# A change to a kernel

A Trainium2 kernel in raw Bass. Each change is traced through the code before it is run; then its result is given, and at the end why.

## The inputs

From the reference program:

~~~python
D_MODEL = 1024
BATCH = 1
SEQ = 512
DEPTH = 1
CHUNK = 64
Q_BLOCK = 128
HEAD_DIM = 64
H_DIFF = 4
H_FOX = 6
H_CHUNK = 6
N_PREV_CHUNKS = 8
REL_CLIP = 128
D_FF = 2816
CONV_WIDTH = 3
PLE_DIM = 256
EPS = 1e-6
NEG_INF = -1e30
W_DIFF = H_DIFF * HEAD_DIM
W_FOX = H_FOX * HEAD_DIM
W_CHUNK = H_CHUNK * HEAD_DIM
MIX_WIDTH = W_DIFF + W_FOX + W_CHUNK
IN_SIZES = (W_DIFF,) * 5 + (W_FOX,) * 3 + (H_FOX,) + (W_CHUNK,) * 3
IN_COLS = sum(IN_SIZES)
IN_SPLITS = tuple(int(c) for c in np.cumsum(IN_SIZES)[:-1])
ALIBI_SLOPES = tuple(2.0 ** (-8.0 * (h + 1) / H_DIFF) for h in range(H_DIFF))
SSD_EXPAND = 2
D_SSD = SSD_EXPAND * D_MODEL
SSD_HEADDIM = 64
SSD_HEADS = D_SSD // SSD_HEADDIM
SSD_GROUPS = 8
SSD_STATE = 128
SSD_CONV = 4
SSD_CHUNK = 128
D_XBC = D_SSD + 2 * SSD_GROUPS * SSD_STATE
POOL_WINDOWS = (2, 4, 8, 16)
POOL_GROUPS = len(POOL_WINDOWS)
D_POOL = D_MODEL
POOL_GDIM = D_POOL // POOL_GROUPS
N_BRANCHES = 2
N_EXPERTS = 64
TOP_K = 8
N_EXPERT_GROUPS = 8
def setup_inputs(seed=0):
    out = dict(first_inputs(seed))
    for name, value in second_inputs(seed + 1).items():
        if name != "x":
            out[name + "_2"] = value
    return out
def setup_inputs(seed=0):
    import zlib
    import numpy as np
    out = dict(_drawn_inputs(seed))
    spreads = {}
    factors = {'rel_bias': 3.892,
     'ln_ple': 3.96,
     'norm_mix_g_2': 6.093,
     'conv_b_2': 48.312,
     'D_skip_2': 64.0,
     'ssd_norm_g_2': 51.416,
     'pool_scale_2': 20.559,
     'final_norm_g_2': 7.783,
     'conv_b': 3.03,
     'norm_ffn_g_2': 8.0,
     'router_bias_2': 8.0}
    for name, (base, spread) in spreads.items():
        noise = np.random.default_rng([zlib.crc32(name.encode()), seed]).standard_normal(out[name].shape)
        drawn = base * np.exp(spread * noise) if base else spread * noise
        out[name] = __import__('jax').numpy.asarray(drawn.astype(out[name].dtype))
    for name, factor in factors.items():
        out[name] = (out[name] * factor).astype(out[name].dtype)
    return out
~~~

## The kernel

This version passes the check below. Parts that the changes do not touch are left out, as marked.

~~~python
import math
from contextlib import ExitStack
import concourse.bass as bass
from concourse import mybir
P = 128
T = 512
D = 1024
KD = D // P
TT = T // P
HD = 64
N_DIFF, N_FOX, N_CHUNK = 4, 6, 6
HEADS = N_DIFF + N_FOX + N_CHUNK
FF = 2816
FT = FF // P
# ... lines 15 to 21 left out
E = 64
# ... lines 23 to 27 left out
COLUMN_SIZES = [
# ... lines 29 to 32 left out
    ("norm_ffn", KD), ("router_bias", E), ("final_norm", KD),
]
SHAPE_SIZES = [("ident", P), ("ones_d", P), ("ones_g", P), ("ones_h", P), ("tri", P), ("ones", P),
# ... lines 36 to 39 left out
    at, found = 0, {}
# ... lines 41 to 56 left out
def two_blocks(nc, A, out_T, u_rows, y_rows):
# ... lines 58 to 63 left out
    with ctx:
# ... lines 65 to 67 left out
        def S(name):
            if name not in sems:
                sems[name] = ctx.enter_context(nc.semaphore(name))
            return sems[name]
# ... lines 72 to 76 left out
        hn = sb("hn", [P, KD, T])
        sq_at = nc.sbuf_base
        sq = sb("sq", [P, 4, T])
# ... lines 80 to 86 left out
        banks = [ctx.enter_context(nc.psum_tensor(f"bank{i}", [P, 512], f32)) for i in range(8)]
# ... lines 88 to 104 left out
        def col(name, i=0, n=1):
            return cols[:, COLS[name][0] + i:COLS[name][0] + i + n]
# ... lines 107 to 109 left out
        ident, ones, tri = const("ident"), const("ones"), const("tri")
# ... lines 111 to 143 left out
        def pt_slot(u):
            return sq[:, u % 8, :] if u % 8 < 4 else att["pt2"][:, u % 8 - 4, :]
# ... lines 146 to 174 left out
        ssd["th"] = sq[:, 2:4, :]
        late = lay(dtk["end"], gs=(16, T), tmp=(2, T), y_sq=(4, T))
        Y_SQ, Y_INV = late["y_sq"], sq[:, 2:4, :]
# ... lines 178 to 197 left out
        moe = lay(0, gu=(4, 2 * KD * FE), dn=(4, 2 * D))
        moe.update(lay(4 * KD * FE, ut=(TT, D), choice=(TT, TOP, E), prod=(TT, TOP, E)))
# ... lines 200 to 204 left out
        moe.update(lay(moe["end"], ssg=(2, FE), sup=(2, FE), shid=(2, FE), shT=(2, 2 * P), sc=(TT, E), ch=(TT, E), mk=(TT, E),
                       left=(TT, E), sel=(TT, E), start=(TT, E), best=(TT, E), gone=(TT, 4, EG), nb=(E,), bend=(E,),
# ... lines 207 to 210 left out
        moe["X"] = hn[:, 0:4, :].rearrange("p (a b) n -> p a (b n)", a=2)
        moe["xT"] = hn[:, 4:8, :].rearrange("p (a b) n -> p a (b n)", a=2)
        moe["y"] = moe["sy"] = sq.rearrange("p (a b) n -> p a (b n)", a=2)
# ... lines 214 to 217 left out
        PLAN_COLS, _ = places([(name, 1) for name in ("lane", "pos", "free", "pairs", "minus", "half", "back", "expert", "last",
                                                      "new", "first", "needed", "key", "fourth", "fourths", "runs")] +
                              [("bstart", E), ("junk", E), ("order", P), ("in1", TT * TOP), ("in2", TT * TOP),
                               ("in3", TT * TOP), ("at", TT * TOP)])
        def pcol(name):
            at, width = PLAN_COLS[name]
            return inv_flat[:, at:at + width]
        PLAN_ROWS, plan_rows = places([("expert", P), ("lane", P), ("free", P), ("needed", MAX_BLOCKS), ("runs", 1),
                                       ("pairs", 1)])
# ... lines 227 to 233 stand in the diff
        LAST_INV = sq[:, :, 0:P]
        u32, i32 = mybir.dt.uint32, mybir.dt.int32
        def ints(name, n, dt):
            return ctx.enter_context(nc.sbuf_tensor(name, [P, n], dt))
        gix = ints("gix", TT * 8, u32)
        eix = ints("eix", TT * TOP, u32)
# ... lines 240 to 304 left out
        for half in range(2):
# ... lines 306 to 320 left out
        for half in range(2):
# ... lines 322 to 328 left out
        for half in range(2):
# ... lines 330 to 360 left out
        for half in range(2):
# ... lines 362 to 364 left out
        for half in range(2):
            add_panel(one(A["w_out_2"], 0, KD, 512 * half, 512 * half + 512), S("product"), PRODUCTS["wo2"] + 4 * half + 4,
                      2 - half, [br_panel + 3] if half == 0 else None)
        router_panel = add_panel(one(A["w_router"], 0, KD, 0, E), S("product"), PRODUCTS["router"] + 1, 0)
# ... lines 369 to 428 left out
        def s_freed(i):
            g, j = divmod(i, 6)
# ... lines 431 to 442 left out
        for v in range(STEPS):
            pair, qt = divmod(v, TT)
# ... lines 445 to 466 left out
        def _(sp):
# ... lines 468 to 484 left out
            def run(m):
                return (sp.value_load(plan[0:1, bass.ds(m + PLAN["expert"], 1)], min_val=0, max_val=E - 1),
# ... lines 487 to 529 left out
            for tt in range(TT):
                for half, (done, value) in enumerate((("norm_out", KD * NORM_OUT["n6"]), ("half_out", 0))):
                    sp.wait_ge(S(done), value + tt + 1)
                    sp.dma_start(out_T[4 * half * P:4 * (half + 1) * P, tt * P:(tt + 1) * P].rearrange("(k p) n -> p k n", p=P),
                                 hn[:, 4 * half:4 * half + 4, tt * P:(tt + 1) * P]).then_inc(S("stored"), 16)
            sp.wait_ge(S("stored"), 16 * 2 * TT)
        @block.gpsimd
        def _(pool_eng):
# ... lines 538 to 604 left out
            pool_eng.wait_ge(S("act_made"), ACT_MADE["g2_row"])
# ... lines 606 to 668 left out
        def _(pe):
# ... lines 670 to 726 left out
            def norm_spread(name):
                pe.wait_ge(S("norm_inv"), NORMS[name] + 1)
                for tt in range(TT):
                    ins = nc.tensor.matmul(banks[NORM][:, tt * P:(tt + 1) * P], NORM_INV[:, tt:tt + 1].to_broadcast([P, P]),
                                           ident, start=True, stop=True)
# ... lines 732 to 745 left out
            for t, (kind, pn, c, width) in enumerate(Z_GROUPS[:FORGET]):
# ... lines 747 to 752 left out
                if kind == "v":
                    now = slice(c * P, (c + 1) * P)
# ... lines 755 to 767 left out
            def late_part(t, k0, k1):
                kind, pn, c, width = Z_GROUPS[t]
                high, low = z_weights(pn, "high"), z_weights(pn, "low")
                now = slice(c * P, (c + 1) * P)
# ... lines 772 to 964 left out
            pe.wait_ge(S("act_made"), ACT_MADE["dtp_done"])
            pe.wait_ge(S("dtp_sums"), 1)
            for c in range(TT):
                ins = nc.tensor.transpose(banks[6][:, 96 * c:96 * c + 96], dtk["dtp"][0:96, c * P:(c + 1) * P],
                                          ident[0:96, 0:96])
# ... lines 970 to 996 left out
            pe.wait_ge(S("act_made"), ACT_MADE["tok_done"])
# ... lines 998 to 1010 left out
            for g in range(SG):
                s = g % 2
                pe.wait_ge(S("xbc_done"), 4 * g + 4)
                for c in range(TT):
                    n = TT * g + c
                    now = slice(c * P, (c + 1) * P)
                    if n >= 1:
                        pe.wait_ge(S("xtok_done"), n)
                    for i in range(2):
                        nc.tensor.transpose(banks[2][:, i * P:(i + 1) * P], ssd["xs"][:, 2 * s + i, now], ident)
                    nc.tensor.transpose(banks[2][:, 2 * P:3 * P], ssd["B"][:, s, now], ident)\
# ... lines 1022 to 1024 left out
                    nc.tensor.matmul(banks[3][:, 0:P], ssd["B"][:, s, now], ssd["C"][:, s, now], start=True,
# ... lines 1026 to 1028 left out
                    for j in range(HPG):
                        hd = HPG * g + j
                        ins = nc.tensor.matmul(banks[4][:, j * P:(j + 1) * P],
                                               CUM_PICK[2 * SH:4 * SH, hd:hd + 1].to_broadcast([2 * SH, P]),
                                               cum_parts[2 * SH:4 * SH, now], start=True, stop=True)
# ... lines 1034 to 1041 left out
                    for j in range(HPG):
                        out = banks[5 + j // 2][HD * (j % 2):HD * (j % 2) + HD, now]
# ... lines 1044 to 1112 left out
            for half in range(2):
                pe.wait_ge(S("h_done"), 3 * KD + half + 2)
                for i in range(4):
                    k = 5 * KD + 4 * half + i
                    ins = nc.tensor.matmul(banks[1 + half][:, i * P:(i + 1) * P], mod[:, k:k + 1].to_broadcast([P, P]), ident,
                                           start=True, stop=True)
            ins.then_inc(S("pe_made"), 1)
            norm_sums("n5", ("sum", 6, 7))
            norm_spread("n5")
            panel_here(pe, router_panel)
# ... lines 1123 to 1135 stand in the diff
                    bank = banks[4 + (2 * tt + half) % 4]
                    if tt >= 2:
                        pe.wait_ge(S("ut_done"), 2 * (tt - 2) + half + 1)
                    for q in range(4):
                        ins = nc.tensor.transpose(bank[:, q * P:(q + 1) * P], hn[:, 4 * half + q, tt * P:(tt + 1) * P],
                                                  ident)
                    ins.then_inc(S("ut_ready"), 1)
            def shared_up(tt):
                if tt >= 2:
                    pe.wait_ge(S("sh_up"), tt - 1)
                product(banks[tt % 2][:, :], lambda k: hn[:, k, tt * P:(tt + 1) * P], lambda k: moe["sgu"][:, k, :],
                        KD).then_inc(S("sh_gu"), 1)
            def shared_transposes(tt):
                pe.wait_ge(S("sh_hid"), tt + 1)
                if tt == 0:
                    pe.wait_ge(S("act_made"), ACT_MADE["sc_done"])
                if tt >= 1:
                    pe.wait_ge(S("sh_hT"), tt)
                for f in range(2):
                    ins = nc.tensor.transpose(banks[2][:, f * P:(f + 1) * P],
                                              moe["shid"][:, tt % 2, f * P:(f + 1) * P], ident)
# ... lines 1157 to 1159 left out
            def shared_down(tt):
                pe.wait_ge(S("h_done"), 4 * KD)
                for half in range(2):
# ... lines 1163 to 1166 left out
                    for q in range(4):
                        nc.tensor.matmul(banks[4 + (2 * tt + half) % 4][:, q * P:(q + 1) * P],
                                         h[:, 4 * half + q, tt * P:(tt + 1) * P], ident, start=q == 0, stop=False)
# ... lines 1170 to 1176 left out
            def counts():
                pe.wait_ge(S("selected"), 1)
                sel = moe["sel"].rearrange("p t e -> p (t e)")
                nc.tensor.matmul(banks[3][:, 0:TT * E], const("before"), sel, start=True, stop=False)
                for back in range(1, TT):
                    nc.tensor.matmul(banks[3][:, back * E:TT * E], ones, sel[:, 0:(TT - back) * E], start=False,
                                     stop=back == TT - 1)
                for tt in range(TT):
                    ins = nc.tensor.matmul(banks[3][:, TT * E:(TT + 1) * E], ones, moe["sel"][:, tt, :], start=tt == 0,
# ... lines 1186 to 1190 left out
            def plan_in_rows():
# ... lines 1192 to 1195 left out
                nc.tensor.matmul(banks[3][0:1, PLAN["needed"]:PLAN["runs"]], pcol("needed"),
                                 ident.rearrange("p (i c) -> p i c", c=2)[:, :, 1], start=True, stop=True)\
                  .then_inc(S("up_through"), 1)
                nc.tensor.matmul(banks[3][0:1, PLAN["runs"]:PLAN["pairs"]], pcol("new"), ones[:, 0:1], start=True,
                                 stop=True).then_inc(S("pe_made"), 1)
# ... lines 1201 to 1229 left out
            def block_transposes(b, p, gathers, half):
                if half == 0:
                    pe.wait_ge(S(f"x_gathered{p}"), gathers * 16)
                for q in range(4):
                    c = (4 * half + q) * P
                    ins = nc.tensor.transpose(banks[half][:, q * P:(q + 1) * P], moe["X"][:, p, c:c + P], ident)
# ... lines 1236 to 1253 left out
            def hidden_transposes(b, p):
                pe.wait_ge(S("moe_hid"), b + 1)
                for f in range(2):
                    ins = nc.tensor.transpose(banks[4][:, f * P:(f + 1) * P],
                                              moe["hid"][:, p, :].rearrange("p (r f) -> p f r", f=2)[:, f, :], ident)
# ... lines 1259 to 1299 left out
        def _(act):
# ... lines 1301 to 1303 left out
            def z_high_part(pn):
                if pn < len(Z_PANELS):
# ... lines 1306 to 1308 left out
                    nc.scalar.activation(z_weights(pn, "high"), z_weights(pn, "whole"), ACT.Copy)\
                      .then_inc(S("w_high"), 1)
            def squares(name, ready, k0=0, k1=KD):
                for k in range(k0, k1):
# ... lines 1313 to 1315 left out
                    nc.scalar.activation(sq[:, k % 4, :], h[:, k, :], ACT.Square).then_inc(S("norm_sq"), 1)
# ... lines 1317 to 1322 left out
            def shifted(name, first):
                for k in range(KD):
                    act.wait_ge(S("norm_mul"), KD * (NORMS[name] - NORMS["n4"]) + k + 1)
                    nc.scalar.activation(hn[:, k, :], hn[:, k, :], ACT.Identity,
# ... lines 1327 to 1332 left out
            def rounded_tiles(name, out):
                for k in range(KD):
                    act.wait_ge(S("norm_out"), KD * NORM_OUT[name] + k + 1)
                    nc.scalar.activation(out[:, k, :], hn[:, k, :], ACT.Copy).then_inc(S("x_high"), 1)
# ... lines 1337 to 1340 left out
            nc.scalar.activation(LAM_EXP, LAM_DOT, ACT.Exp).then_inc(S("act_made"), 1)
# ... lines 1342 to 1350 left out
            for t, (kind, pn, c, width) in enumerate(Z_GROUPS[:FORGET]):
# ... lines 1352 to 1355 left out
                if kind == "qk":
                    if j >= 4:
                        act.wait_ge(S("qk_sum"), j - 3)
                    nc.scalar.activation(sq[:, j % 4, :], bank[:, :], ACT.Square).then_inc(S("qk_sq"), 1)
# ... lines 1360 to 1364 left out
                nc.scalar.activation(att["V"][:, c, v0:v0 + width], bank[:, 0:width], ACT.Copy)\
# ... lines 1366 to 1369 left out
            nc.scalar.activation(fgt["x"][0:N_FOX, :], banks[FORGET_BANK][0:N_FOX, :], ACT.Identity,
                                 bias=col("fgate")[0:N_FOX, :]).then_inc(S("v_done"), 1)
# ... lines 1372 to 1378 left out
            nc.scalar.activation(fgt["l"][0:N_FOX, :], fgt["l"][0:N_FOX, :], ACT.Ln, bias=1.0)\
              .then_inc(S("act_made"), 1)
            def late_v_copied(v):
# ... lines 1382 to 1384 left out
                nc.scalar.activation(att["V"][:, c, v0:v0 + width], banks[LATE_V_BANK][:, 0:width], ACT.Copy)\
# ... lines 1386 to 1393 left out
            def transposed(u):
# ... lines 1395 to 1400 left out
                nc.scalar.activation(pt_slot(u)[:, 0:W], banks[4 + u % 2][:, 0:W], ACT.Copy).then_inc(S("pt_done"), 1)
            def heads_out(pair):
                act.wait_ge(S("o_ready"), TT * pair + TT)
                nc.scalar.activation(hn[:, pair, :], banks[6 + pair % 2][:, :], ACT.Copy).then_inc(S("o_done"), 1)
# ... lines 1405 to 1411 left out
            def round_heads(pair):
                act.wait_ge(*((S("qk_done"), N_QK + pair + 1) if pair < N_DIFF // 2 else (S("o_done"), pair + 1)))
                nc.scalar.activation(wo_x_high[:, pair, :], hn[:, pair, :], ACT.Copy).then_inc(S("x_high"), 1)
            for v in range(STEPS + 4):
# ... lines 1416 to 1430 left out
                if v == 11:
                    act.wait_ge(S("o_done"), N_DIFF // 2)
                    for i in range(2):
                        nc.scalar.activation(inv[:, i, :], hn[:, i, :], ACT.Square).then_inc(S("qk_sq"), 1)
# ... lines 1435 to 1440 left out
            def high_part(pair):
# ... lines 1442 to 1444 left out
                nc.scalar.activation(up_high(pair), up_columns(pair, slot(up_panels[pair // 2], 512)), ACT.Copy)\
# ... lines 1446 to 1456 left out
            nc.scalar.activation(C_ACT, col("c", 0, KD), ACT.Silu).then_inc(S("act_made"), 1)
# ... lines 1458 to 1463 left out
            for p in range(FT):
                for part in range(2):
# ... lines 1466 to 1469 left out
                    ch = FT * part + p
                    nc.scalar.activation(ffn["cv"][:, i % 6, :], banks[i % 6][:, :], ACT.Identity,
                                         scale=col("conv_w", 2 * 2 * FT + ch), bias=col("conv_b", ch))\
# ... lines 1473 to 1477 left out
            def unit_high(j):
# ... lines 1479 to 1481 left out
                nc.scalar.activation(unit_weights(j, "high"), unit_weights(j, "whole"), ACT.Copy)\
                  .then_inc(S("w_high"), 1)
            def hidden_parts(k0, k1):
                for k in range(k0, k1):
                    act.wait_ge(S("hid_done"), FT)
                    nc.scalar.activation(hidden_high(k), ffn["hid"][:, k, :], ACT.Copy).then_inc(S("hid_high"), 1)
# ... lines 1488 to 1501 left out
            for t in range(KD):
# ... lines 1503 to 1507 left out
                nc.scalar.activation(ple["gt"][:, t % 2, :], banks[2 * (t % 3)][:, :], ACT.Sigmoid)\
# ... lines 1509 to 1512 left out
            def in2_high_part(u):
# ... lines 1514 to 1516 left out
                nc.scalar.activation(in2_part(u, "high"), in2_part(u, "whole"), ACT.Copy).then_inc(S("w_high"), 1)
# ... lines 1518 to 1520 left out
            for k in range(KD):
                act.wait_ge(S("norm_mul"), KD if k == KD - 1 else k + 1)
                nc.scalar.activation(in2_x[k][:, :], hn[:, k, :], ACT.Identity, bias=mod[:, k:k + 1]).then_inc(S("x_high"), 1)
            nc.scalar.activation(EXP_A, col("A_log")[0:SH, :], ACT.Exp).then_inc(S("act_made"), 1)
            act.wait_ge(S("product"), PRODUCTS["x"] + 1)
            nc.scalar.activation(pool["raw"][0:SH, :], banks[0][0:SH, :], ACT.Identity,
                                 bias=col("dt_bias")[0:SH, :]).then_inc(S("x_copied"), 1)
# ... lines 1528 to 1533 left out
            nc.scalar.activation(pool["ab"][0:SH, :], pool["l"][0:SH, :], ACT.Ln, bias=1.0)\
              .then_inc(S("act_made"), 1)
            act.wait_ge(S("pads"), 2)
            for i in range(1, 9):
# ... lines 1538 to 1540 left out
                nc.scalar.activation(pool["x"][:, (i - 1) % 2, PAD:PAD + T], banks[i % 6][:, :], ACT.Copy)\
# ... lines 1542 to 1545 left out
            nc.scalar.activation(dtk["dtp"][2 * SH:3 * SH, :], pool["a"][0:SH, :], ACT.Exp, scale=-1.0)\
              .then_inc(S("act_made"), 1)
            act.wait_ge(S("pe_made"), PE_MADE["tok_ready"])
            act.wait_ge(S("dtp_sums"), 3)
            nc.scalar.activation(cum_parts[2 * SH:3 * SH, :], cum_high[0:SH, :].bitcast(f32), ACT.Copy)
            nc.scalar.activation(dtk["tok"], banks[6][:, 0:TT * 96].rearrange("p (c n) -> p c n", n=96),
                                 ACT.Copy).then_inc(S("act_made"), 1)
            for t in range(KD):
                act.wait_ge(S("product"), PRODUCTS["pool"] + t + 1)
                act.wait_ge(S("product"), PRODUCTS["pool"] + 2 * (t // 2) + 2)
                nc.scalar.activation(mix["pooled"][:, t, :], banks[t % 6][:, :], ACT.Copy,
                                     scale=col("pool_scale", t)).then_inc(S("pool_out"), 1)
# ... lines 1558 to 1565 left out
            def read_tile(i):
                g, j = divmod(i, 6)
# ... lines 1568 to 1579 left out
                ch = {0: 2 * g, 1: 2 * g + 1, 2: 16 + g, 3: 24 + g}[j]
                buf = {0: ssd["xs"][:, 2 * s, :], 1: ssd["xs"][:, 2 * s + 1, :], 2: ssd["B"][:, s, :],
                       3: ssd["C"][:, s, :]}[j]
                nc.scalar.activation(buf, banks[i % 2][:, :], ACT.Identity, scale=col("conv_w2", 3 * 32 + ch),
                                     bias=col("conv_b2", ch)).then_inc(S("s_tap3"), 1)
# ... lines 1585 to 1589 left out
            def copy_gate(t, bank):
                act.wait_ge(S("product"), PRODUCTS["gates"] + t + 1)
                nc.scalar.activation(gate_tile(t), banks[bank][:, :], ACT.Copy).then_inc(S("gs_copied"), 1)
# ... lines 1593 to 1597 left out
            for g in range(SG):
                for c in range(TT):
# ... lines 1600 to 1604 left out
                    nc.scalar.activation(ssd["xtok"][:, n % 2, :], banks[2][:, 0:3 * P], ACT.Copy)\
# ... lines 1606 to 1623 left out
            def br_high_part(k):
# ... lines 1625 to 1629 left out
                nc.scalar.activation(br_weights(k, "high"), br_weights(k, "whole"), ACT.Copy).then_inc(S("w_high"), 1)
            def yn_high_part(k):
# ... lines 1632 to 1636 left out
                nc.scalar.activation(yn_high_tile(k), mix["yn"][:, k, :], ACT.Copy).then_inc(S("y_high"), 1)
# ... lines 1638 to 1657 left out
            for k in range(2, 16):
                yn_high_part(k)
                br_high_part(k)
                if 4 <= k < 4 + KD:
                    act.wait_ge(S("yn_done"), 2 * SG)
                    nc.scalar.activation(pooled_high_tile(k - 4), mix["pooled"][:, k - 4, :], ACT.Copy)\
                      .then_inc(S("pooled_high"), 1)
                if k < 10:
                    for t in (2 * k - 4, 2 * k - 3):
                        act.wait_ge(S("gs_copied"), t + 1)
                        nc.scalar.activation(gate_tile(t), gate_tile(t), ACT.Sigmoid).then_inc(S("gs_done"), 1)
# ... lines 1669 to 1674 left out
            for k in range(KD):
                act.wait_ge(S("mixed"), KD + 2 * k + 2)
                nc.scalar.activation(mixed_high[:, k, :], hn[:, k, :], ACT.Copy).then_inc(S("x_high"), 1)
            after_wo2 = lambda k: (S("h_done"), 3 * KD + k + 1)
            high_weights("wo2", 2, S("product"), PRODUCTS["wo2"] + 2)
            squares("n5", after_wo2, 0, 2)
            high_weights("wo2", 3, S("product"), PRODUCTS["wo2"] + 4)
            squares("n5", after_wo2, 2)
            act.wait_ge(S("pe_made"), PE_MADE["g2_spread"])
            nc.scalar.activation(moe["g2"][:, 0:512], banks[1][:, :], ACT.Copy)
# ... lines 1685 to 1691 stand in the diff
                    columns = moe["ut"][:, tt, :].rearrange("p (k r) -> p k r", k=KD)
                    nc.scalar.activation(columns[:, :, HD * half:HD * half + HD],
                                         banks[4 + (2 * tt + half) % 4][:, :].rearrange("p (r k) -> p k r", k=KD),
                                         ACT.Copy).then_inc(S("ut_done"), 1)
                act.wait_ge(S("ut_done"), 2 * tt + 2)
# ... lines 1697 to 1703 stand in the diff
            def shared_gate(tt):
                act.wait_ge(S("sh_gu"), tt + 1)
                if tt >= 2:
                    act.wait_ge(S("sh_hid"), tt - 1)
                nc.scalar.activation(moe["ssg"][:, tt % 2, :], banks[tt % 2][:, 0:FE], ACT.Silu)
                nc.scalar.activation(moe["sup"][:, tt % 2, :], banks[tt % 2][:, FE:2 * FE], ACT.Copy)\
                  .then_inc(S("sh_up"), 1)
            def shared_hidden(tt):
# ... lines 1712 to 1714 left out
                nc.scalar.activation(moe["shT"][:, tt % 2, :], banks[2][:, 0:2 * P], ACT.Copy).then_inc(S("sh_hT"), 1)
            def shared_out(tt):
                if tt >= 2:
                    act.wait_ge(S(f"shared_stored{tt % 2}"), 16)
                for half in range(2):
                    act.wait_ge(S("sh_y"), 2 * tt + half + 1)
                    nc.scalar.activation(moe["sy"][:, tt % 2, 512 * half:512 * half + 512],
                                         banks[4 + (2 * tt + half) % 4][:, :], ACT.Copy).then_inc(S("y_copied"), 1)
# ... lines 1723 to 1736 left out
            def block_rows(b, p):
                for half in range(2):
                    act.wait_ge(S("moe_tr"), b * 2 + (half + 1))
                    nc.scalar.activation(moe["xT"][:, p, 512 * half:512 * half + 512], banks[half][:, :], ACT.Copy)\
# ... lines 1741 to 1756 left out
            nc.scalar.activation(RECIP[:, 0:TT], EPS_COLUMN.to_broadcast([P, TT]), ACT.Sqrt)
            def last_half(tt):
                act.wait_ge(S("acc_T"), 2 * tt + 2)
                for q in range(4):
                    ins = nc.scalar.activation(hn[:, 4 + q, tt * P:(tt + 1) * P], banks[2 * tt + 1][:, q * P:(q + 1) * P],
                                               ACT.Copy, scale=col("final_norm", 4 + q))
# ... lines 1763 to 1774 left out
        def _(dve):
# ... lines 1776 to 1785 left out
            def apply_norm(name, gain, done):
# ... lines 1787 to 1789 left out
                for k in range(KD):
                    nc.vector.scalar_tensor_tensor(hn[:, k, :], h[:, k, :], gain(k), banks[NORM][:, :], ALU.mult,
                                                   ALU.mult).then_inc(S("norm_" + done), 1)
            def low_parts(high, first):
                for k in range(KD):
                    dve.wait_ge(S("x_high"), first + k + 1)
                    nc.vector.tensor_tensor(x_low[:, k, :], hn[:, k, :], high[:, k, :].bitcast(f32), ALU.subtract)\
                      .then_inc(S("x_low"), 1)
            def add_squares(name, k):
# ... lines 1799 to 1801 left out
                nc.vector.tensor_tensor(SQ_SUM, sq[:, 0, :] if k == 1 else SQ_SUM, sq[:, k % 4, :], ALU.add)\
                  .then_inc(S("norm_added"), 1)
            dve.wait_ge(S("cols_in"), 16)
            nc.vector.tensor_scalar(col("conv_w2", 0, 5 * 32), col("conv_w2", 0, 5 * 32), 0.5, None, ALU.mult)\
              .then_inc(S("prepared"), 1)
            for i in range(2):
                nc.vector.tensor_tensor_reduce(out=inv[:, 1, 64 * i:64 * i + 64], in0=col("lam", 128 * i, 64),
                                               in1=col("lam", 128 * i + 64, 64), scale=1.0, scalar=0.0,
                                               op0=ALU.mult, op1=ALU.add, accum_out=LAM_DOT[:, i:i + 1])\
                  .then_inc(S("prepared"), 1)
            nc.vector.tensor_scalar(SUBLN, col("subln"), 1.0 - LAM_INIT, None, ALU.mult).then_inc(S("prepared"), 1)
            for k in range(1, KD):
                add_squares("n1", k)
            apply_norm("n1", lambda k: col("ln_mix", k), "out")
            low_parts(z_x_high, 0)
            dve.wait_ge(S("act_made"), ACT_MADE["lam_exp"])
# ... lines 1818 to 1830 left out
            for t, (kind, *_) in enumerate(Z_GROUPS[:FORGET]):
                if kind == "qk":
# ... lines 1833 to 1835 left out
                    nc.vector.scalar_tensor_tensor(att["qk"][:, j, :], banks[t % 6][:, :],
                                                   col("qk_gain", QK_GAIN[j]), inv[:, j % 2, :], ALU.mult,
                                                   ALU.mult).then_inc(S("qk_done"), 1)
                    j += 1
            def forget_sums():
                dve.wait_ge(S("act_made"), ACT_MADE["fg_ln"])
                x, l = fgt["x"][0:N_FOX, :], fgt["l"][0:N_FOX, :]
                step(nc.vector.scalar_tensor_tensor(x, x, 0.0, l, ALU.min, ALU.subtract))
                step(nc.vector.tensor_tensor_scan(l, ones[0:N_FOX, 0:1].to_broadcast([N_FOX, T]), x, 0.0, ALU.mult,
# ... lines 1845 to 1883 left out
            def sub_normed(i):
                dve.wait_ge(S("qk_sum"), N_QK + i + 2)
                nc.vector.scalar_tensor_tensor(hn[:, i, :], hn[:, i, :], SUBLN, banks[SUB_BANK][:, :], ALU.mult, ALU.mult)\
                  .then_inc(S("qk_done"), 1)
            def heads_low(pair):
                dve.wait_ge(S("x_high"), KD + pair + 1)
                nc.vector.tensor_tensor(x_low[:, pair, :], hn[:, pair, :], wo_x_high[:, pair, :].bitcast(f32), ALU.subtract)\
# ... lines 1891 to 1921 left out
            apply_norm("n2", lambda k: col("ln_ffn", k), "out")
# ... lines 1923 to 1937 left out
            dve.wait_ge(S("act_made"), ACT_MADE["c_act"])
            for i in range(2 * FT):
                p, part = divmod(i, 2)
                ch = FT * part + p
                cv, u = ffn["cv"][:, i % 6, :], banks[i % 6]
                dve.wait_ge(S("tap2"), i + 1)
                for back in (1, 2):
                    nc.vector.scalar_tensor_tensor(cv[:, back:T], u[:, 0:T - back],
                                                   col("conv_w", (2 - back) * 2 * FT + ch), cv[:, back:T],
# ... lines 1947 to 1960 left out
            for half in range(2):
# ... lines 1962 to 1968 left out
                if half == 0:
                    dve.wait_ge(S("ada_columns"), 2 * N_ADA)
                    nc.vector.tensor_tensor(mod[:, :], banks[NORM][:, 0:N_ADA * KD], col("b_ada", 0, N_ADA * KD),
                                            ALU.add).then_inc(S("mod_done"), 1)
            apply_norm("n3", lambda k: col("ln_ple", k), "out")
# ... lines 1974 to 1990 left out
            modulated("n4", col("norm_mix", 0, KD), KD)
            for k in range(KD):
                dve.wait_ge(S("x_high"), 4 * KD + k + 1)
                nc.vector.scalar_tensor_tensor(x_low[:, k, :], hn[:, k, :], mod[:, k:k + 1], in2_x[k][:, :].bitcast(f32),
                                               ALU.add, ALU.subtract).then_inc(S("x_low"), 1)
            dve.wait_ge(S("act_made"), ACT_MADE["dt_ln"])
            dve.wait_ge(S("act_made"), ACT_MADE["expA"])
# ... lines 1998 to 2000 left out
            for c in range(TT):
                now = slice(c * P, (c + 1) * P)
                counted_step(nc.vector.tensor_tensor_scan(sums[:, now], ones[0:SH, :], pool["a"][0:SH, now], 0.0,
                                                          ALU.mult, ALU.add))
            steps_done()
            for c in range(TT):
                now = slice(c * P, (c + 1) * P)
                nc.vector.tensor_scalar(pool["a"][0:SH, now], sums[:, now], sums[:, (c + 1) * P - 1:(c + 1) * P],
# ... lines 2009 to 2011 left out
            nc.vector.tensor_tensor(CUM_PICK[2 * SH:4 * SH, :], ident[2 * SH:4 * SH, 2 * SH:3 * SH],
                                    ident[2 * SH:4 * SH, 3 * SH:4 * SH], ALU.add).then_inc(S("dtp_sums"), 1)
# ... lines 2014 to 2042 left out
            def read_tile(i):
                nonlocal taps
                g, j = divmod(i, 6)
# ... lines 2046 to 2054 left out
                ch = {0: 2 * g, 1: 2 * g + 1, 2: 16 + g, 3: 24 + g}[j]
# ... lines 2056 to 2058 left out
                for back in (1, 2, 3):
                    nc.vector.scalar_tensor_tensor(buf[:, back:T], banks[i % 2][:, 0:T - back],
                                                   col("conv_w2", (3 - back) * 32 + ch), buf[:, back:T], ALU.mult,
# ... lines 2062 to 2069 left out
            dve.wait_ge(S("act_made"), ACT_MADE["tok_done"])
            for i in range(6):
                read_tile(i)
            for g in range(SG):
                s = g % 2
                for c in range(TT):
                    n = TT * g + c
                    b = n % 2
                    now = slice(c * P, (c + 1) * P)
                    per_head = lambda first: dtk["tok"][:, c, first + HPG * g:first + HPG * g + HPG]\
                        .unsqueeze(2).to_broadcast([P, HPG, HD])
# ... lines 2081 to 2099 left out
                    nc.vector.tensor_tensor(heads(ssd["CE"][:, b, :], P), heads(ssd["Ex"][:, b, :], P),
                                            ssd["C"][:, s, now].unsqueeze(1).to_broadcast([P, HPG, P]), ALU.mult)\
# ... lines 2102 to 2104 left out
                    nc.vector.tensor_tensor(heads(ssd["L"][:, b, :], P), heads(ssd["L"][:, b, :], P),
                                            ssd["CB"][:, b, :].unsqueeze(1).to_broadcast([P, HPG, P]), ALU.mult)\
# ... lines 2107 to 2112 left out
                    if c < TT - 1:
                        k = 3 * g + c
                        if c > 0:
                            dve.wait_ge(S("state_done"), k)
                            nc.vector.tensor_tensor(heads(ssd["carry"], HD), heads(ssd["state"], HD),
                                                    heads(ssd["Ex"][:, b, :], P)[:, :, P - 1:P]
                                                    .to_broadcast([P, HPG, HD]), ALU.mult)\
# ... lines 2120 to 2128 left out
                for i in range(2):
                    y = mix["yn"][:, 2 * g + i, :]
                    nc.vector.scalar_tensor_tensor(y, ssd["xs"][:, 2 * s + i, :], col("D_skip", 2 * g + i),
# ... lines 2132 to 2141 left out
            for g in range(SG):
# ... lines 2143 to 2148 left out
                for i in range(2):
                    y = mix["yn"][:, 2 * g + i, :]
                    nc.vector.scalar_tensor_tensor(y, y, col("ssd_norm", 2 * g + i), Y_INV[:, g % 2, :], ALU.mult,
# ... lines 2152 to 2154 left out
            for t in range(KD):
                dve.wait_ge(S("product"), PRODUCTS["ssd_out"] + 15 + t + 1)
                dve.wait_ge(S("gs_done"), t + 1)
                nc.vector.tensor_tensor(hn[:, t, :], banks[t][:, :], gate_tile(t), ALU.mult)\
                  .then_inc(S("mixed"), 1)
            for t in range(KD):
# ... lines 2161 to 2165 left out
                nc.vector.tensor_tensor(hn[:, t, :], hn[:, t, :], late["tmp"][:, t % 2, :], ALU.add)\
# ... lines 2167 to 2174 left out
            modulated("n5", col("norm_ffn", 0, KD), 4 * KD)
            iota = const("iota")
            groups = lambda ap: ap.rearrange("p t (g e) -> p (t g) e", e=E // EG)
            over = lambda ap: ap.rearrange("p t g -> p (t g)").unsqueeze(2).to_broadcast([P, TT * EG, E // EG])
            flat = lambda ap: ap.rearrange("p t e -> p (t e)")
            ch, mk, best, gsum, gm, gneg = (moe[name] for name in ("ch", "mk", "best", "gsum", "gm", "gneg"))
            counted_step(nc.vector.tensor_scalar(moe["shift"][:, 0:1], const("row"), float(HALF_ROWS), float(Y_ROWS), ALU.is_ge,
                                                 ALU.mult))
            step(nc.vector.tensor_copy(place_i[:, 0:1], const("row")))
            counted_step(nc.vector.tensor_scalar(slot_i[:, 0:1], place_i[:, 0:1], 3, None, ALU.bitwise_and))
            counted_step(nc.vector.tensor_scalar(slot_i[:, 1:2], place_i[:, 0:1], 2, None, ALU.arith_shift_right))
            step(nc.vector.tensor_scalar(slot_i[:, 2:3], place_i[:, 0:1], 1, None, ALU.arith_shift_right))
# ... lines 2187 to 2194 stand in the diff
                for g in range(EG):
                    counted_step(nc.vector.max(best[:, tt, 8 * g:8 * g + 8], ch[:, tt, 8 * g:8 * g + 8]))
            steps_done()
            step(nc.vector.tensor_tensor(flat(gsum), groups(best)[:, :, 0], groups(best)[:, :, 1], ALU.add))
            for tt in range(TT):
                counted_step(nc.vector.max(moe["gtop"][:, tt, :], gsum[:, tt, :]))
            steps_done()
# ... lines 2202 to 2205 left out
            step(nc.vector.tensor_tensor(moe["gone"], moe["gf"][:, :, 0:4].unsqueeze(3).to_broadcast([P, TT, 4, EG]),
                                         iota[:, 0:EG].unsqueeze(1).unsqueeze(1).to_broadcast([P, TT, 4, EG]),
# ... lines 2208 to 2210 left out
            step(nc.vector.tensor_tensor(groups(mk), groups(ch), over(gm), ALU.mult))
# ... lines 2212 to 2224 left out
            step(nc.vector.tensor_tensor(choice, moe["ef"].unsqueeze(3).to_broadcast([P, TT, TOP, E]),
                                         iota[:, 0:E].unsqueeze(1).unsqueeze(1).to_broadcast([P, TT, TOP, E]),
                                         ALU.is_equal))
            dve.wait_ge(S("pe_made"), PE_MADE["counted"])
            count = banks[3][:, TT * E:(TT + 1) * E]
# ... lines 2230 to 2232 left out
            step(nc.vector.tensor_tensor_scan(moe["bend"], ones[:, 0:E], moe["nb"], 0.0, ALU.mult, ALU.add))
            step(nc.vector.tensor_tensor(pcol("bstart"), moe["bend"], moe["nb"], ALU.subtract))
            step(nc.vector.scalar_tensor_tensor(moe["start"], pcol("bstart").unsqueeze(1).to_broadcast([P, TT, E]),
                                                float(HALF_ROWS), banks[3][:, 0:TT * E].rearrange("p (t e) -> p t e", e=E),
                                                ALU.mult, ALU.add))
            step(nc.vector.tensor_scalar(pcol("pairs"), moe["bend"][:, E - 1:E], -1.0, None, ALU.add))
# ... lines 2239 to 2242 left out
            step(nc.vector.scalar_tensor_tensor(pcol("half"), pcol("lane"), pcol("fourth"), pcol("pos"), ALU.mult, ALU.add))
# ... lines 2244 to 2247 left out
            for name in ("expert", "last"):
                step(nc.vector.tensor_scalar(pcol(name), pcol(name), float(E - 1), None, ALU.min))
# ... lines 2250 to 2255 left out
            step(nc.vector.tensor_copy(pcol("runs"), banks[3][:, 0:1]))
# ... lines 2257 to 2259 left out
            step(nc.vector.tensor_tensor(prod, choice, moe["start"].unsqueeze(2).to_broadcast([P, TT, TOP, E]), ALU.mult))
# ... lines 2261 to 2265 left out
            dve.wait_ge(S("act_made"), ACT_MADE["sc_done"])
            step(nc.vector.tensor_tensor(prod, choice, moe["sc"].unsqueeze(2).to_broadcast([P, TT, TOP, E]), ALU.mult))
# ... lines 2268 to 2271 left out
            step(nc.vector.scalar_tensor_tensor(wk, wk, ROUTED_SCALE, moe["wsum"].unsqueeze(2).to_broadcast([P, TT, TOP]),
# ... lines 2273 to 2276 left out
            counted_step(nc.vector.tensor_copy(pcol("at"), block_i[:, :]))
# ... lines 2278 to 2281 left out
                step(nc.vector.tensor_scalar(pcol(f"in{j}"), pcol("at"), pcol("fourths"), None, ALU.is_ge))
# ... lines 2283 to 2286 left out
            step(nc.vector.scalar_tensor_tensor(blk, pcol("at"), 2.0, blk, ALU.mult, ALU.add))
            step(nc.vector.tensor_tensor(in1, in1, in2, ALU.subtract))
            step(nc.vector.scalar_tensor_tensor(spot, in1, float(HALF_ROWS), spot, ALU.mult, ALU.add))
            step(nc.vector.scalar_tensor_tensor(moe["val"], moe["spot"], -1.0,
                                                const("tokens").unsqueeze(2).to_broadcast([P, TT, TOP]), ALU.mult,
# ... lines 2292 to 2294 left out
            for tt in range(TT):
                if tt >= 2:
                    dve.wait_ge(S("table_part"), tt - 1)
                by_block = lambda ap: ap[:, tt, :].unsqueeze(2).to_broadcast([P, TOP, MAX_BLOCKS])
                tokens_part, weights_part = (moe["OHb"][:, tt % 2, :, j * MAX_BLOCKS:(j + 1) * MAX_BLOCKS] for j in range(2))
                counted_step(nc.vector.tensor_tensor(moe["OHs"][:, tt % 2, :, :],
                                                     moe["spot"][:, tt, :].unsqueeze(2).to_broadcast([P, TOP, P]),
                                                     iota.unsqueeze(1).to_broadcast([P, TOP, P]), ALU.is_equal))
                step(nc.vector.tensor_tensor(tokens_part, by_block(moe["blk"]),
                                             iota[:, 0:MAX_BLOCKS].unsqueeze(1).to_broadcast([P, TOP, MAX_BLOCKS]),
# ... lines 2305 to 2349 left out
            def last_h(tt):
                dve.wait_ge(S(f"panel_in_slot{tt}"), counted[tt] + 32)
                nc.vector.tensor_tensor(acc[0][:, tt, :], acc[0][:, tt, :], acc[1][:, tt, :], ALU.add).then_inc(S("h_done"), 1)
            def last_inverse(tt):
                dve.wait_ge(S("norm_root"), NORMS["n6"] + tt + 1)
                step(nc.vector.reciprocal(RECIP[:, tt:tt + 1], RECIP[:, tt:tt + 1]))
                nc.vector.tensor_scalar(LAST_INV[:, tt, :], ident, RECIP[:, tt:tt + 1], None, ALU.mult)\
                  .then_inc(S("norm_inv"), 1)
            def last_out(tt):
                dve.wait_ge(S("acc_T"), 2 * tt + 1)
                nc.vector.tensor_tensor(hn[:, 0:4, tt * P:(tt + 1) * P], banks[2 * tt].rearrange("p (k n) -> p k n", n=P),
# ... lines 2361 to 2373 stand in the diff
    key = np.arange(T)[None, :] - (T - P)
    parts = {
        "ident": (p == j) * 1.0,
        "ones_d": np.full((P, P), 1.0 / D),
        "ones_g": np.full((P, P), 1.0 / 256),
        "ones_h": (p // HD == j // HD) / float(HD),
# ... lines 2380 to 2394 left out
def kernel(**inputs):
# ... lines 2396 to 2409 left out
    columns = {
# ... lines 2411 to 2420 left out
        "router_bias": everywhere(x["router_bias_2"]), "final_norm": tiles(x["final_norm_g_2"]),
# ... lines 2422 to 2447 left out
~~~

## The check

Each version is built for the chip and then run in the instruction-level simulator with its race detector on. The run must end, and the outputs must be finite and agree with the reference within bounds. A version can fail by a data race, a semaphore race, a deadlock, NaN or inf, wrong values, a read of memory that it has not written, or a refusal by the build. The simulator fills memory that was never written with NaN and refuses most reads of bytes that still belong to an earlier tile.

## Change 1, to the kernel above

~~~diff
--- before.py
+++ after.py
@@ -227,7 +227,8 @@
         PLAN = {name: first for name, (first, _) in PLAN_ROWS.items()}
         assert PLAN["pairs"] < 512
         plan = shp[:, SHAPES["dist"][0]:SHAPES["dist"][0] + plan_rows].bitcast(mybir.dt.int32)
-        SCORES_T = sq[0:E, 0, :]
+        SCORES_T = sq[:, 0, 0:T // 2]
+        SCORES = banks[2][:, 0:TT * E].rearrange("p (q h e) -> p h q e", h=2, e=E)
         acc = [lay(n * TT * D, acc=(TT, D))["acc"] for n in range(2)]
         moe.update(lay(late["end"] + 2 * KD * P, g2=(D,)))
         LAST_SUM = ROW_SUM[:, 0:TT]
@@ -1123,13 +1124,14 @@
             w = slot(router_panel, E)
             for k in range(KD):
                 normed("n5", k)
-                ins = nc.tensor.matmul(banks[0][0:E, :], w[:, k, :], hn[:, k, :], start=k == 0, stop=k == KD - 1)
+                for half in range(2):
+                    ins = nc.tensor.matmul(banks[0][E * half:E * half + E, 0:T // 2], w[:, k, :],
+                                           hn[:, k, T // 2 * half:T // 2 * (half + 1)], start=k == 0, stop=k == KD - 1)
             ins.then_inc(S("product"), 1)
             def score_transposes():
                 pe.wait_ge(S("act_made"), ACT_MADE["scores"])
-                for tt in range(TT):
-                    ins = nc.tensor.transpose(banks[2][:, tt * E:(tt + 1) * E], SCORES_T[:, tt * P:(tt + 1) * P],
-                                              ident[0:E, 0:E])
+                for q in range(TT // 2):
+                    ins = nc.tensor.transpose(banks[2][:, q * P:(q + 1) * P], SCORES_T[:, q * P:(q + 1) * P], ident)
                 ins.then_inc(S("pe_made"), 1)
             def row_transposes(tt):
                 for half in range(2):
@@ -1685,7 +1687,7 @@
             nc.scalar.activation(moe["g2"][:, 512:D], banks[2][:, :], ACT.Copy).then_inc(S("act_made"), 1)
             shifted("n5", 3 * KD)
             act.wait_ge(S("product"), PRODUCTS["router"] + 1)
-            nc.scalar.activation(SCORES_T, banks[0][0:E, :], ACT.Sigmoid).then_inc(S("act_made"), 1)
+            nc.scalar.activation(SCORES_T, banks[0][:, 0:T // 2], ACT.Sigmoid).then_inc(S("act_made"), 1)
             def row_tiles(tt):
                 for half in range(2):
                     act.wait_ge(S("ut_ready"), 2 * tt + half + 1)
@@ -1697,7 +1699,7 @@
                 act.dma_start(u_rows[tt * P:(tt + 1) * P, :], moe["ut"][:, tt, :]).then_inc(S("u_stored"), 16)
             row_tiles(0)
             act.wait_ge(S("ch_done"), 1)
-            nc.scalar.activation(moe["sc"], banks[2][:, 0:TT * E].rearrange("p (t e) -> p t e", e=E), ACT.Copy)\
+            nc.scalar.activation(moe["sc"].rearrange("p (h q) e -> p h q e", h=2), SCORES, ACT.Copy)\
               .then_inc(S("act_made"), 1)
             for tt in range(1, TT):
                 row_tiles(tt)
@@ -2187,8 +2189,8 @@
             step(nc.vector.tensor_copy(inv_flat[:, PLAN_COLS["lane"][0]:PLAN_COLS["lane"][0] + 3], slot_i[:, 0:3]))
             step(nc.vector.tensor_scalar(pcol("free"), pcol("free"), 1.0, None, ALU.add))
             dve.wait_ge(S("pe_made"), PE_MADE["sc_ready"])
-            nc.vector.tensor_tensor(ch, banks[2][:, 0:TT * E].rearrange("p (t e) -> p t e", e=E),
-                                    col("router_bias", 0, E).unsqueeze(1).to_broadcast([P, TT, E]), ALU.add)\
+            nc.vector.tensor_tensor(ch.rearrange("p (h q) e -> p h q e", h=2), SCORES,
+                                    col("router_bias", 0, E).unsqueeze(1).unsqueeze(1).to_broadcast([P, 2, TT // 2, E]), ALU.add)\
               .then_inc(S("ch_done"), 1)
             dve.wait_ge(S("ch_done"), 1)
             for tt in range(TT):
@@ -2361,13 +2363,14 @@
                                         col("final_norm", 0, 4).unsqueeze(2).to_broadcast([P, 4, P]), ALU.mult)\
                   .then_inc(S("norm_out"), 1)
             last_h(0)
+            last_h(1)
             last_inverse(0)
             for tt in range(TT):
-                if tt + 1 < TT:
-                    last_h(tt + 1)
-                last_out(tt)
+                if tt + 2 < TT:
+                    last_h(tt + 2)
                 if tt + 1 < TT:
                     last_inverse(tt + 1)
+                last_out(tt)
 def shape_constants(np):
     p = np.arange(P)[:, None]
     j = np.arange(P)[None, :]
~~~

### Trace

1. The hunks, in order.
- Hunk 1: `SCORES_T` goes from `sq[0:E, 0, :]` to `sq[:, 0, 0:T // 2]`. A new view `SCORES` covers columns 0 to 255 of `banks[2]`.
- Hunk 2: the router product becomes two matmuls per k into `banks[0]` partitions 0-63 and 64-127, columns 0 to 255. `score_transposes` does two 128-wide transposes instead of four 64-row ones.
- Hunk 3: the sigmoid reads `banks[0][:, 0:256]`.
- Hunk 4: the copy into `moe["sc"]` reads through `SCORES`.
- Hunk 5: the DVE bias add into `ch` reads through `SCORES`.
- Hunk 6: the final DVE order of `last_h`, `last_inverse` and `last_out` changes.

2. Do two accumulation groups open at once in `banks[0]` destroy each other? For k=0, half 0 starts on partitions 0-63 (quadrants 0 and 1) and half 1 starts on 64-127 (quadrants 2 and 3). The Trainium skill's PSUM page says a first matmul clears bits over the bank times the quadrants it writes, and that groups in different quadrants are independent. For k=3 both matmuls have `start=False` and add where their own bits are set. For k=7 both stop. Each half gets exactly one start, so no partial sum is lost.

3. Shapes of that product: `w[:, k, :]` is [128, 64] and the moving operand is `hn[:, k, 0:256]`, then `hn[:, k, 256:512]`. The output is [64, 256] fp32, which is 1 KiB and lies within one bank. Output start partition 64 is a 32-aligned column tile. Both halves use the full 128 rows, so there are no different row tiles in one bank. `ins` is the half-1 matmul of k=7. The TensorE page says matmuls complete in program order, so the single `product` increment covers both halves, and its count stays one.

4. The newly written quadrants 2 and 3 of `banks[0]`: can an earlier reader still be there? The matmuls follow `normed("n5", k)`, hence the n5 statistics, hence the squares behind `after_wo2` and every residual add. The g2 spread used banks 1 and 2. The wo2 results had therefore been consumed before n5 could exist. The later user, `shared_up(0)`, has no printed wait. It was already required to follow the sigmoid's read of the lower partitions, and that read is still one instruction with the same increment. The call order of `shared_up(0)` against `score_transposes` is left out, but the diff does not touch it.

5. The sigmoid: input [128, 256], output `sq[:, 0, 0:256]`, also [128, 256]. All 128 partitions by 256 columns were written by step 3, so nothing unwritten is read. Does the output overwrite live data in `sq[64:128, 0, 0:256]`? Slot 0 held the n5 squares, read by `add_squares`. The sigmoid waits `PRODUCTS["router"] + 1`, which lies behind the normalised `hn`, and so behind those reads. Views made from `sq_at` are in left-out lines and cannot be checked here.

6. The bytes afterwards: `moe["sy"]` slot 0 is `sq[:, 0:2, :]`, first written by `shared_out(0)`, which waits `sh_y`. What keeps that behind the transposes' reads is PE order, provided `shared_down(0)` is called later than `score_transposes`; that order is unprinted and unchanged. Columns 256-511 of slot 0 are no longer written by the sigmoid, and no printed reader of `SCORES_T` touches them: q=0 reads 0-127 and q=1 reads 128-255.

7. Does the index mapping put each token in its tile? `SCORES_T` row 64h+e, column c holds expert e of token 256h+c. Transpose q writes `banks[2][p, 128q + 64h + e]` for token 256h+128q+p, whose tile is 2h+q. `SCORES` splits columns as (q h e) with h=2 and e=64, so q=2, and orders them h, q, e. The destination splits the four tiles as (h q), giving tile 2h+q.
- h=0, q=0: columns 0-63, tile 0.
- h=0, q=1: columns 128-191, tile 1.
- h=1, q=0: columns 64-127, tile 2.
- h=1, q=1: columns 192-255, tile 3.
All four agree on both the `sc` and the `ch` side.

8. Operand legality. Each transpose has a [128, 128] input, the full `ident` and a 512-byte-per-partition fp32 output at byte 0 or 512 of bank 2. `SCORES` has free steps 64, 128 and 1 with counts 2, 2 and 64, so three free dimensions. The bias broadcast is [P, 2, 2, 64], from two `unsqueeze(1)` calls. DVE `tensor_tensor` takes three free dimensions in the printed `choice` and `gone` operations too. Only one of the add's inputs is in PSUM. The ACT copy has the same shape on both sides, and no later dimension steps across partitions.

9. Semaphores and bank 2. `score_transposes` waits `ACT_MADE["scores"]`, which follows both ACT copies that read g2 from banks 1 and 2 on the same queue. One `pe_made` increment remains, on the last transpose. DVE waits `sc_ready`, then increments `ch_done`. ACT waits `ch_done` before its own read of bank 2, so the two engines do not meet there.

10. The last order on DVE, run out:
- Before: h0, inv0, h1, out0, inv1, h2, out1, inv2, h3, out2, inv3, out3.
- After: h0, h1, inv0; h2, inv1, out0; h3, inv2, out1; inv3, out2; out3.
Each function runs once per tile and in rising tile order. The cumulative values of `h_done`, `norm_inv` and `norm_out` therefore keep their meaning, and the SP stores that wait on `value + tt + 1` still match.

11. Can inv1 before out0 close a cycle? Inv1 waits `norm_root` for tile 1, which needs ACT to have seen h1, issued well before. If ACT runs `last_half(0)` first, that needs `acc_T` >= 2, which PE reaches with `norm_inv` for tile 0; inv0 has been issued. `last_half` waits only on `acc_T`. Inv3 before out2 is the same: h3 and inv2 precede it. Tiles use banks 2tt and 2tt+1, eight distinct banks, so reuse gives no reason for a PE wait on out0 before tile 1. The PE and ACT loops themselves are left out.

12. Could h2 before out0 starve? It waits `panel_in_slot2` at `counted[2] + 32`. The printed SP tail holds only stores, so its `norm_out` wait does not gate a load issued earlier. The issuing lines are unprinted. `acc` gives each tile its own `[:, tt, :]`, so no slot has to be freed by out0.

13. Data hazards of the new order: `last_inverse` writes `LAST_INV[:, tt, :]`, a separate slice per tile, and `last_out` writes its own `hn` columns. `step` still waits between the reciprocal and its use as a scalar. ACT's square for tile 2 may now run beside out0; its scratch output is unprinted, and beside out0 the old order already allowed tile 1's.

14. Weighing: the layout change agrees on producer and both consumers, the PSUM groups are separated by quadrant, and the tail keeps its counts. The riskiest new access is the half-1 accumulation into `banks[0][64:128]`, closed by `banks[0][E * half:E * half + E, 0:T // 2]`, which falls in its own quadrants. The residual risk is a hang in the tail through unseen ACT, PE or load ordering, then an unseen alias of `sq`. The forecast is that the version will pass.

Verdict before the run: it passes the check (chance of passing: 88 in 100).

### Result

The version passed the check. It also gave the right result on a Trainium2 chip.

## Why change 1 passed

A near version failed with a data race:

~~~text
PsumBankConflict: PSUM bank conflict (core 0): PE WRITE(bank2) and the earlier PE WRITE(bank2) both use PSUM bank 2, partitions 0-31, and nothing orders them: the earlier instruction is PE instruction #6458 and engine PE is only synchronized with PE instructions through #6448. PSUM collision: two Tensor Engine matmuls from different row tiles (stationary operands at SBUF partitions 0 and 64, tiling mode 64x128) write the same PSUM bank quadrant (partitions 0-127 and 0-127) without ordering. The PE array runs different row tiles of one tiling mode concurrently; on trn2 this is NRT error 1004 (PSUM_COLLISION) at 4 or more fp32 columns per matmul and silently wrong sums at 1-2 columns.
[cut]
~~~

From that version to this one:

~~~diff
--- before.py
+++ after.py
@@ -229,4 +229,5 @@
         plan = shp[:, SHAPES["dist"][0]:SHAPES["dist"][0] + plan_rows].bitcast(mybir.dt.int32)
         SCORES_T = sq[:, 0, 0:T // 2]
+        SCORES = banks[2][:, 0:TT * E].rearrange("p (q h e) -> p h q e", h=2, e=E)
         acc = [lay(n * TT * D, acc=(TT, D))["acc"] for n in range(2)]
         moe.update(lay(late["end"] + 2 * KD * P, g2=(D,)))
@@ -1130,9 +1131,6 @@
             def score_transposes():
                 pe.wait_ge(S("act_made"), ACT_MADE["scores"])
-                for tt in range(TT):
-                    half, q = divmod(tt, TT // 2)
-                    now = slice(E * half, E * half + E)
-                    ins = nc.tensor.transpose(banks[2][:, tt * E:(tt + 1) * E], SCORES_T[now, q * P:(q + 1) * P],
-                                              ident[now, now])
+                for q in range(TT // 2):
+                    ins = nc.tensor.transpose(banks[2][:, q * P:(q + 1) * P], SCORES_T[:, q * P:(q + 1) * P], ident)
                 ins.then_inc(S("pe_made"), 1)
             def row_transposes(tt):
@@ -1702,5 +1700,5 @@
             row_tiles(0)
             act.wait_ge(S("ch_done"), 1)
-            nc.scalar.activation(moe["sc"], banks[2][:, 0:TT * E].rearrange("p (t e) -> p t e", e=E), ACT.Copy)\
+            nc.scalar.activation(moe["sc"].rearrange("p (h q) e -> p h q e", h=2), SCORES, ACT.Copy)\
               .then_inc(S("act_made"), 1)
             for tt in range(1, TT):
@@ -2192,6 +2190,6 @@
             step(nc.vector.tensor_scalar(pcol("free"), pcol("free"), 1.0, None, ALU.add))
             dve.wait_ge(S("pe_made"), PE_MADE["sc_ready"])
-            nc.vector.tensor_tensor(ch, banks[2][:, 0:TT * E].rearrange("p (t e) -> p t e", e=E),
-                                    col("router_bias", 0, E).unsqueeze(1).to_broadcast([P, TT, E]), ALU.add)\
+            nc.vector.tensor_tensor(ch.rearrange("p (h q) e -> p h q e", h=2), SCORES,
+                                    col("router_bias", 0, E).unsqueeze(1).unsqueeze(1).to_broadcast([P, 2, TT // 2, E]), ALU.add)\
               .then_inc(S("ch_done"), 1)
             dve.wait_ge(S("ch_done"), 1)
~~~

The place that could most easily break is `score_transposes`. The change packs scores of token halves onto partitions 0-63 and 64-127 of `SCORES_T`, and everything transposed lands in `banks[2]`.

The near version sliced `SCORES_T[now, ...]` with `ident[now, now]`, so tiles 0-1 used stationary operands at partition 0 and tiles 2-3 at partition 64. Its message names those partitions, tiling mode 64x128 and PE writes to bank 2. The pair is likely among those transposes, such as tiles 1 and 2; the message quotes no line. Each writes 64 fp32 columns, above the message's limit of 4.

The deciding rule is in the message and on the PSUM page, which agree: different row tiles of one tiling mode may not write one bank and quadrant without ordering.

The line that holds is `SCORES_T[:, q * P:(q + 1) * P], ident)`: both transposes take all 128 rows, so only one row tile exists. In the kernel before the change, `sq[0:E, 0, :]` kept all four at partition 0.

A full transpose leaves columns ordered q, h, e; `SCORES`, read as h, q, e by the `ch` add and the `sc` copy, restores tile 2h+q. The near version on a chip: not run.

The trace in hindsight. The forecast was right. Step 8 held the deciding fact, "a [128, 128] input, the full `ident`", but drew no row-tile conclusion from it. Step 3 applied the row-tile rule only to the router product, and step 14 ranked that product's `banks[0]` half as riskiest; the near run shows the bank 2 transposes are where a close variant fails. Step 7's four column ranges recount correctly.

Step 5 (other views at `sq_at`), step 6 (call order), steps 11 and 12 (PE, ACT and load order) and step 13 (`step`'s body, the square's scratch) rested on left-out lines. The pass settles them for the simulator, and the chip run gave the right result; neither shows the unseen lines.

To carry over. When data are packed onto the upper partitions and then transposed or multiplied in parts, check each TensorE instruction's start partition, row count and tiling mode: parts at partitions 0 and 64 of one tiling mode that write one PSUM bank and quadrant unordered collide, while one full 128-row transpose does not.
